# A change to a kernel

A Trainium2 kernel in Tile. Each change is traced through the code before it is run; then its result is given, and at the end why.

## The inputs

From the reference program:

~~~python
D_MODEL = 1024
BATCH = 1
SEQ = 1024
DEPTH = 1
CHUNK = 64
MLSTM_HEADS = 8
MLSTM_HEAD_DIM = D_MODEL // MLSTM_HEADS
MLSTM_WIDTH = MLSTM_HEADS * MLSTM_HEAD_DIM
MLSTM_CONV = 4
GATE_SOFT_CAP = 15.0
HGRN_HEADS = 8
HGRN_EXPAND = D_MODEL // HGRN_HEADS
HGRN_HEAD_DIM = D_MODEL // HGRN_HEADS
HGRN_KEY_WIDTH = HGRN_HEADS * HGRN_EXPAND
HGRN_WIDTH = HGRN_HEADS * HGRN_HEAD_DIM
HGRN_BLOCK = 16
D_FF = 2816
FFN_CONV = 3
RMS_EPS = 1e-6
NEG_BIG = -1e30
PROJ_COLS = (2 * MLSTM_WIDTH, MLSTM_WIDTH, MLSTM_WIDTH, MLSTM_HEADS, MLSTM_HEADS,
             HGRN_KEY_WIDTH, HGRN_KEY_WIDTH, HGRN_WIDTH, HGRN_WIDTH, D_MODEL, D_MODEL)
PROJ_WIDTH = sum(PROJ_COLS)
OFF_MLSTM_F = 4 * MLSTM_WIDTH + MLSTM_HEADS
kernel_name = 'hybrid_mlstm_hgrn2_convffn_adaln'
_first_inputs = setup_inputs
_narrow_inputs = setup_inputs
~~~

The reference program's inputs, by name, type and shape:

~~~text
x: float32 [1, 1024, 1024]
c: float32 [1, 1024]
ada_w: float32 [1, 1024, 6144]
ada_b: float32 [1, 6144]
mix_norm_w: float32 [1, 1024]
in_w: float32 [1, 1024, 10256]
in_b: float32 [1, 10256]
mlstm_conv_w: float32 [1, 4, 2048]
mlstm_conv_b: float32 [1, 2048]
mlstm_norm_w: float32 [1, 1024]
hgrn_lower_bounds: float32 [1, 1024]
hgrn_norm_w: float32 [1, 1024]
out_w: float32 [1, 1024, 1024]
ffn_norm_w: float32 [1, 1024]
ffn_up_w: float32 [1, 1024, 5632]
ffn_conv_w: float32 [1, 3, 5632]
ffn_conv_b: float32 [1, 5632]
ffn_down_w: float32 [1, 2816, 1024]
final_norm_w: float32 [1024]
~~~

## The kernel

This version passes the check below. Parts that the changes do not touch are left out, as marked.

~~~python
import heapq
from contextlib import ExitStack
import concourse.bass as bass
import concourse.tile as tile
from concourse import mybir
from concourse._compat import with_exitstack
F32 = mybir.dt.float32
F32R = mybir.dt.float32r
U8 = mybir.dt.uint8
AF = mybir.ActivationFunctionType
OP = mybir.AluOpType
P = 128
D = 1024
S = 1024
NT = S // P
KD = D // P
NH = 8
DFF = 2816
NF = DFF // P
# ... lines 20 to 22 left out
OFF_Q, OFF_K, OFF_V, OFF_O, OFF_I = 0, 1024, 2048, 3072, 4096
OFF_HQ, OFF_HF, OFF_HV, OFF_HG, OFF_GA, OFF_GB = 4112, 5136, 6160, 7184, 8208, 9232
# ... lines 25 to 27 left out
NJ = NF // 2
# ... lines 29 to 34 left out
FR0 = 1
AT1 = 5
AT = 6
LO = 4
DN0 = 150
DNPACE = 16
FR = 14
# ... lines 42 to 51 left out
def trunk(ctx, tc, x, c, ada_w, ada_b, mix_norm_w, in_w, in_b, mlstm_conv_w, mlstm_conv_b,
# ... lines 53 to 55 left out
    PE, ACT, DVE, POOL, SP = nc.tensor, nc.scalar, nc.vector, nc.gpsimd, nc.sync
    PSUM = bass.MemoryType.PSUM
    ctx.enter_context(tc.manual_schedule())
    consts = ctx.enter_context(tc.tile_pool(name="consts", bufs=1))
    hpool = ctx.enter_context(tc.tile_pool(name="hpool", bufs=1))
    wpool = ctx.enter_context(tc.tile_pool(name="wpool", bufs=RING))
    small = ctx.enter_context(tc.tile_pool(name="small", bufs=2))
    vso = ctx.enter_context(tc.tile_pool(name="vso", bufs=1))
    vv = ctx.enter_context(tc.tile_pool(name="vv", bufs=1))
    mm = ctx.enter_context(tc.tile_pool(name="mm", bufs=4, space=PSUM))
# ... lines 66 to 76 left out
    zd = [[tc.dram_tile([P, D], F32, name=f"zdram{j}_{i}") for i in range(4)] for j in range(NJ)]
    x2d, out2d = x[0], out[0]
    inw, upw, downw, outw, adaw = in_w[0], ffn_up_w[0], ffn_down_w[0], out_w[0], ada_w[0]
    def mm_bank():
        return mm.tile([P, 512], F32, name="mmb")
    def sd_bank():
        return sd.tile([P, 512], F32, name="sdb")
    clock = {"slot": 0, "seq": 0}
    tasks = []
    def spawn(gen, delay=0):
        clock["seq"] += 1
        heapq.heappush(tasks, (clock["slot"] + delay, clock["seq"], gen))
    def step():
        due, _, gen = heapq.heappop(tasks)
# ... lines 91 to 94 left out
    def tick():
        clock["slot"] += 1
        while tasks and tasks[0][0] <= clock["slot"]:
            step()
    def force(cond):
        while not cond():
            step()
# ... lines 102 to 107 left out
    def run(gen):
        for _ in gen:
            tick()
    ident = consts.tile([P, P], F32, name="ident")
    ones = consts.tile([P, P], F32, name="ones")
# ... lines 113 to 116 left out
    POOL.affine_select(out=ident, in_=ident, compare_op=OP.not_equal, fill=1.0, base=0,
                       pattern=[[-1, P]], channel_multiplier=1)
# ... lines 119 to 126 left out
    def rows_to_cols(dst, r, n):
        ps = sd_bank()
        PE.transpose(ps[:, :n], r[:n, :], ident[:n, :n])
        DVE.tensor_copy(dst, ps[:, :n])
    def rstd_into(dst, ms, scale):
        n = dst.shape[-1]
        DVE.tensor_scalar(dst, ms, scale, EPS, op0=OP.mult, op1=OP.add)
        POOL.tensor_tensor(out=dst, in0=dst, in1=nhalf[:, :n], op=OP.pow)
    hi_T = hpool.tile([P, KD, S], F32R, name="hiT")
    lo_T = hpool.tile([P, KD, S], F32R, name="loT")
    class Stream:
# ... lines 138 to 141 left out
        def add(self, srcs, k, n, ready=None):
            self.items.append((srcs, k, n, ready))
            self.wpos.append(len(self.items) - 1)
            return len(self.wpos) - 1
        def load(self):
            i = self.nload
            self.nload += 1
            srcs, k, n, ready = self.items[i]
            if ready is not None:
                force(ready)
            t = wpool.tile([P, WIDE], F32, name="wraw", bufs=RAW)
            v = t[:, :k * n].rearrange("p (k n) -> p k n", k=k)
            for lo, ln, src in srcs:
                SP.dma_start(out=v[:, :, lo:lo + ln], in_=src)
            self.raw[i] = t
        def split(self):
            self.split_hi()()
        def split_hi(self):
            i = self.nsplit
            self.nsplit += 1
            while self.nload <= i:
                self.load()
            _, k, n, _ = self.items[i]
            t = self.raw.pop(i)[:, :k * n]
            hi = wpool.tile([P, WIDE], F32R, name="whi")
            lo = wpool.tile([P, WIDE], F32R, name="wlo")
            ACT.activation(hi[:, :k * n], t, AF.Copy)
            self.parts[i] = (hi[:, :k * n].rearrange("p (k n) -> p k n", k=k),
                             lo[:, :k * n].rearrange("p (k n) -> p k n", k=k))
            def split_lo(eng=DVE):
                eng.tensor_tensor(out=lo[:, :k * n], in0=t, in1=hi[:, :k * n].bitcast(F32),
                                  op=OP.subtract)
            return split_lo
        def ahead(self, w):
            w = min(w + RING, len(self.wpos) - 1)
            last = self.wpos[w]
# ... lines 178 to 187 left out
        def get(self, w):
            if self.wpos[w] not in self.parts:
                self.ahead(w - RING)
            return self.parts[self.wpos[w]]
    st = Stream()
    def col_src(wm, col, n):
        return wm.rearrange("(k p) n -> p k n", p=P)[:, :, col:col + n]
    def tok_items(wm, col, extra=None):
# ... lines 196 to 206 left out
    def tok_block(items, evac, ncols=512, before=None, seq=tuple(range(NT)), after=None):
        segs = [(0, 512)] if ncols == 512 else [(0, 264), (264, 264)]
        for t in seq:
            if before is not None:
                before(t)
            ps = [mm_bank() for _ in segs]
            ts = slice(t * P, (t + 1) * P)
            for k in range(KD):
                whi, wlo = st.get(items[k // 2])
                for a, w in ((hi_T, whi), (hi_T, wlo), (lo_T, whi)):
                    for b, (o, n) in zip(ps, segs):
                        PE.matmul(b[:, :n], lhsT=a[:, k, ts], rhs=w[:, k % 2, o:o + n],
                                  start=(k == 0 and a is hi_T and w is whi),
                                  stop=(k == KD - 1 and a is lo_T))
                if k % 2 == 1 and t == seq[-1]:
                    if after is not None:
                        after(k // 2)
                    else:
                        st.after(items[k // 2], DEFER * (k // 2))
                if k < KD - 1:
                    yield
            evac(t, ps)
            yield
    def feat_half(item, half):
        whi, wlo = st.get(item)
        ps = mm_bank()
# ... lines 233 to 242 left out
        for half in range(2):
# ... lines 244 to 248 left out
    plan = {}
    modc = consts.tile([P, 16], F32, name="modc")
    cs = consts.tile([P, KD], F32, name="csil")
    def ada_rest():
        def load(i):
            blk, q = divmod(i, 4)
            t = ev.tile([P, 2, 256], F32, name="araw")
            SP.dma_start(out=t, in_=col_src(adaw, 2 * D + blk * 256, 256)[:, 2 * q:2 * q + 2, :])
            return t
        nxt = load(0)
        for blk in range(16):
            a = ev.tile([P, 256], F32, name="adaacc", bufs=1)
            for q in range(4):
                cur = nxt
                if blk * 4 + q < 63:
                    nxt = load(blk * 4 + q + 1)
                yield APACE
                for kk in range(2):
                    col = cs[:, q * 2 + kk:q * 2 + kk + 1]
                    if q == 0 and kk == 0:
                        DVE.tensor_scalar(a, cur[:, kk, :], col, None, op0=OP.mult)
                    else:
                        DVE.scalar_tensor_tensor(a, cur[:, kk, :], col, a, op0=OP.mult, op1=OP.add)
            yield APACE
            vec, part = divmod(blk, 4)
            ps = sd_bank()
            if vec in (0, 3):
                PE.matmul(ps[:, :256], lhsT=ones, rhs=a, start=True, stop=True)
                DVE.tensor_copy(a[0:1, :], ps[0:1, :256])
                SP.dma_start(out=gate_dram[vec // 3:vec // 3 + 1, part * 256:part * 256 + 256], in_=a[0:1, :])
            else:
                for j in range(2):
                    PE.matmul(ps[:, j:j + 1], lhsT=a[:, j * P:(j + 1) * P], rhs=ones[:, 0:1],
                              start=True, stop=True)
                o = (vec - 1) * 8 + part * 2
                DVE.tensor_copy(modc[:, o:o + 2], ps[:, 0:2])
        ada_done.append(1)
    ada_done = []
    def dn_combine():
        for j in range(NJ):
            r = pw.tile([P, 2, D], F32, name="dnr")
            for i in range(2):
                f = 2 * j + i
                SP.dma_start(out=r[:, i, :], in_=downw[f * P:(f + 1) * P, :])
            yield DNPACE
            while not dn_ok:
                yield 4
            b11, b12, b21, b22 = (r[:, i, n * 512:n * 512 + 512] for i in range(2) for n in range(2))
            combine(POOL, b11, b12, b11)
            combine(POOL, b12, b22, b12)
            yield 12
            while not dn_ok:
                yield 4
            combine(POOL, b22, b22, b11)
            combine(POOL, b21, b21, b22)
            yield 10
            SP.dma_start(out=td[j], in_=r)
            yield 10
        dn_done.append(1)
    dn_ok, dn_done = [], []
    def combine(eng, o, x, y, op=OP.subtract):
        eng.tensor_tensor(out=o, in0=x, in1=y, op=op)
# ... lines 311 to 315 left out
    for g in range(2):
        for kind, ov, oo, og in (("A", OFF_V, OFF_O, OFF_GA), ("B", OFF_HV, OFF_HG, OFF_GB)):
            first = kind == "A" and g == 0
# ... lines 319 to 335 left out
    gmix = consts.tile([P, KD], F32, name="gmix")
    smix = consts.tile([P, 16], F32, name="smix")
    gff = consts.tile([P, KD], F32, name="gff")
    sff = consts.tile([P, KD], F32, name="sff")
    def transposed(src, hf):
        ps = sd_bank()
        for j in range(4):
            PE.transpose(ps[:, j * P:(j + 1) * P], src[:, (hf * 4 + j) * P:(hf * 4 + j + 1) * P], ident)
        return ps.rearrange("p (j t) -> p j t", j=4)
    def modulate(t, d, gain, shift, pvs, eng=(ACT, DVE), hfs=(0, 1)):
        ts = slice(t * P, (t + 1) * P)
        for hf in hfs:
            ks = slice(hf * 4, hf * 4 + 4)
            for j in range(4):
                k = hf * 4 + j
                if eng[hf] is ACT:
                    ACT.activation(d[:, k, :], pvs[hf][:, j, :], AF.Identity, bias=shift[:, k:k + 1],
                                   scale=gain[:, k:k + 1])
                else:
                    DVE.tensor_scalar(d[:, k, :], pvs[hf][:, j, :], gain[:, k:k + 1], shift[:, k:k + 1],
                                      op0=OP.mult, op1=OP.add)
            ACT.activation(hi_T[:, ks, ts], d[:, ks, :], AF.Copy)
    def modulate_lo(t, d, hfs=(0, 1)):
        ts = slice(t * P, (t + 1) * P)
        for hf in hfs:
            ks = slice(hf * 4, hf * 4 + 4)
            DVE.tensor_tensor(out=lo_T[:, ks, ts], in0=d[:, ks, :], in1=hi_T[:, ks, ts].bitcast(F32),
                              op=OP.subtract)
    def bias_tile(off, extra=None):
        b = ev.tile([P, 528], F32, name="bias")
        ACT.dma_start(out=b[:, :512], in_=bcast_row(in_b, off, 512))
        if extra is not None:
            ACT.dma_start(out=b[:, 512:528], in_=bcast_row(in_b, extra, 16))
        return b
# ... lines 370 to 374 left out
    def v_evac(v, bias, first):
        def f(t, ps):
            b3 = bias[:, :512].rearrange("p (h d) -> p h d", h=4)
            if not first:
                DVE.tensor_add(v[:, t, :, 0:P], ps[0].rearrange("p (h d) -> p h d", h=4), b3)
                return
            DVE.tensor_add(v[:, t, 0:2, 0:P], ps[0][:, :256].rearrange("p (h d) -> p h d", h=2),
                           b3[:, 0:2])
            DVE.tensor_add(v[:, t, 2, 0:8], ps[0][:, 256:264], bias[:, 256:264])
            DVE.tensor_add(v[:, t, 2, 8:P], ps[1][:, 0:120], bias[:, 264:384])
            DVE.tensor_add(v[:, t, 3, 0:P], ps[1][:, 120:248], bias[:, 384:512])
            DVE.tensor_add(gpre[:, t, :], ps[1][:, 248:264], bias[:, 512:528])
        return f
    def small_columns():
# ... lines 389 to 396 left out
        for i, (_, dst) in enumerate(jobs):
# ... lines 398 to 411 left out
        POOL.affine_select(out=negm, in_=negm, compare_op=OP.is_ge, fill=NEG, base=0,
                           pattern=[[1, P]], channel_multiplier=-1)
# ... lines 414 to 424 left out
        for i, m in enumerate((2, 8, 32)):
# ... lines 426 to 428 left out
            between(mf[:, 0:96].rearrange("p (b q j) -> p b q j", q=3, j=m),
                    ones[:, 0:96].rearrange("p (b q j) -> p b q j", q=3, j=m), 4 * m,
                    (nb, [[-m, 3], [0, m]]), 0, m)
            between(mf[:, 96:128].rearrange("p (b j) -> p b j", j=m),
                    ones[:, 0:32].rearrange("p (b j) -> p b j", j=m), 4 * m, (nb, [[0, m]]), m, m)
            between(mf[:, 128:192].rearrange("p (b j) -> p b j", j=2 * m),
                    ones[:, 0:64].rearrange("p (b j) -> p b j", j=2 * m), 4 * m, (nb, [[0, 2 * m]]), 0, m)
            POOL.tensor_copy(lmask[:, 64 + i * 192:256 + i * 192], mf[:, 0:192])
    def gate_math(tmp):
# ... lines 438 to 441 left out
        POOL.affine_select(out=triu, in_=ones, compare_op=OP.is_ge, fill=0.0, base=0,
                           pattern=[[1, P]], channel_multiplier=-1)
        ACT.activation(th, gpre, AF.Tanh, scale=1.0 / CAP)
        DVE.tensor_scalar(li, th[:, :, 0:8], CAP, None, op0=OP.mult)
        ACT.activation(e, th[:, :, 8:16], AF.Exp, scale=-CAP)
        DVE.tensor_scalar(u, e, 1.0, None, op0=OP.add)
        ACT.activation(lf, u, AF.Ln)
        DVE.scalar_tensor_tensor(w, u, 1.0, e, op0=OP.subtract, op1=OP.subtract)
# ... lines 450 to 453 left out
        pb = sd_bank()
        lf2 = lf.rearrange("p t h -> p (t h)")
        PE.matmul(pb[:, 0:64], lhsT=triu, rhs=lf2, start=True, stop=True)
        pl = sd_bank()
        PE.matmul(pl[:, 0:64], lhsT=ones, rhs=lf2, start=True, stop=True)
# ... lines 459 to 465 left out
        ACT.activation(ebl.rearrange("p t h -> p (t h)"), pl[:, 0:64], AF.Exp)
        yield 4
        pt = sd_bank()
        PE.transpose(pt[0:64, 0:P], bc, ident)
        bt = tmp[0:64, 512:640]
        DVE.tensor_copy(bt, pt[0:64, 0:P])
        ACT.dma_start(out=bc_dram, in_=bt)
    def xload(sp, t, q):
        xt = sp.tile([P, D], F32, name="xt0", bufs=4)
        q.dma_start(out=xt, in_=x2d[t * P:(t + 1) * P, :])
        return xt
    def xsquare(xt, junk):
        s = small.tile([P, 2], F32, name="xss", bufs=4)
        ACT.activation(junk, xt, AF.Square, accum_out=s[:, 0:1])
        return s
    def xT_tile(sp):
        return sp.tile([P, KD, P], F32, name="xT", bufs=3)
    def xscale(xt, s):
        rstd_into(s[:, 1:2], s[:, 0:1], 1.0 / D)
        DVE.tensor_scalar(xt, xt, s[:, 1:2], None, op0=OP.mult)
    with tc.tile_pool(name="start", bufs=1) as sp:
        r0 = sp.tile([P, P], F32, name="r0")
        r1 = sp.tile([P, P], F32, name="r1")
# ... lines 489 to 583 stand in the diff
        return hd.tile(shape, dt, name=tag, bufs=2 if tag in ("q", "k") else 1)
    bq = lambda j: bcols[:, j:j + 1]
    convw = lambda tap, j: bcols[:, 48 + tap * 16 + j:49 + tap * 16 + j]
    def conv_head(j, scale, dst):
        pre = hdt([P, 1028], "pre")
        POOL.memset(pre[:, 0:3], 0.0)
        acc = hdt([P, 1028], "acc")
        def work(half):
            hs = slice(half * 512, half * 512 + 512)
            o = half * 512
            for tap in range(3):
                DVE.scalar_tensor_tensor(acc[:, hs], pre[:, o + tap:o + tap + 512], convw(tap, j),
                                         acc[:, hs], op0=OP.mult, op1=OP.add)
                if tap < 2:
                    yield 1
            ACT.activation(dst[:, hs], acc[:, hs], AF.Sigmoid)
            yield 2
            DVE.scalar_tensor_tensor(dst[:, hs], acc[:, hs], scale, dst[:, hs], op0=OP.mult, op1=OP.mult)
        def f(half, ps):
            o = half * 512
            ACT.activation(pre[:, 3 + o:515 + o], ps, AF.Identity, bias=bq(j))
            ACT.activation(acc[:, o:o + 512], ps, AF.Identity, bias=cb3[:, j:j + 1], scale=convw(3, j))
            spawn(work(half), 1)
        return f
    CG = ((0, 1, 2), (3, 4, 5), (6, 7))
    side_done = set()
    def out_mult(so, inited, hl, c0, n, src):
        i = 0
        while i < n:
            is_in = (hl, c0 + i) in inited
            j = i
            while j < n and ((hl, c0 + j) in inited) == is_in:
                inited.add((hl, c0 + j))
                j += 1
            sv = so[:, c0 + i:c0 + j, hl * P:(hl + 1) * P]
            if is_in:
                DVE.tensor_mul(sv, sv, src[:, i:j])
            else:
                DVE.tensor_copy(sv, src[:, i:j])
            i = j
    def mlstm_side(key, prev, hl, h, qx, k, R, prev_fin, inited, ss, den, a):
        while (prev is not None and prev not in side_done) or not (prev_fin is None or prev_fin):
# ... lines 626 to 631 left out
        q, qt = qx[:, 0:S], qx[:, S:2 * S]
        ACT.activation(qt, row2, AF.Exp)
        POOL.tensor_tensor(out=row, in0=row, in1=negm.unsqueeze(1).to_broadcast([P, NT, P]), op=OP.add)
        yield 4
        POOL.tensor_tensor(out=qt, in0=qt, in1=q, op=OP.mult)
        kt = hdt([P, NT, P], "kt")
        for b in range(2):
            ps = sd_bank()
# ... lines 640 to 671 left out
        for cg in CG:
# ... lines 673 to 679 left out
            pv = ps[:, :n * 129].rearrange("p (t d) -> p t d", t=n)
# ... lines 681 to 687 left out
    def hq_evac(h, qx):
        def f(half, ps):
            d = qx.rearrange("p (t x) -> p t x", t=NT)[:, half * 4:half * 4 + 4, 0:P]
            pv = ps.rearrange("p (t x) -> p t x", t=4)
# ... lines 692 to 699 left out
    def hgrn_side(key, prev, hl, h, qx, f, R, prev_fin, inited, ss, a):
        yield 1
        while (prev is not None and prev not in side_done) or not (prev_fin is None or prev_fin):
# ... lines 703 to 708 left out
        for hf in range(2):
# ... lines 710 to 759 left out
        for hf, h in enumerate(halves):
# ... lines 761 to 821 left out
        for b in range(2):
# ... lines 823 to 829 left out
            pv = ps.rearrange("p (t d) -> p t d", t=4)
# ... lines 831 to 837 left out
    def gate_evac(so, inited, bias, silu):
        def f(t, ps):
# ... lines 840 to 846 left out
            while hl < 4:
# ... lines 848 to 853 left out
                dst = g if is_in else so[:, t, :]
# ... lines 855 to 868 left out
        DVE.scalar_tensor_tensor(den, den, 1.0, r, op0=OP.max, op1=OP.max)
# ... lines 870 to 874 left out
    def split_cols(ps, hf, t):
        ts = slice(t * P, (t + 1) * P)
        pv = ps.rearrange("p (j t) -> p j t", j=4)
        hv = hi_T[:, hf * 4:hf * 4 + 4, ts]
        ACT.activation(hv, pv, AF.Copy)
        DVE.tensor_tensor(out=lo_T[:, hf * 4:hf * 4 + 4, ts], in0=pv, in1=hv.bitcast(F32),
                          op=OP.subtract)
    yt_done = set()
    def gate_row(i, vec, gv, gb):
        SP.dma_start(out=gv, in_=bass.AP(tensor=gate_dram.tensor, offset=gate_dram.offset + i * D,
                                         ap=[[0, P], [1, D]]))
        SP.dma_start(out=gb, in_=bcast_row(ada_b, vec * D, D))
        POOL.tensor_tensor(out=gv, in0=gv, in1=gb, op=OP.add)
        return gv
    def mix_round(g, kind, v, prev_fin):
        A = kind == "A"
        first = A and g == 0
        last = not A and g == 1
# ... lines 893 to 916 left out
        if not first:
# ... lines 918 to 922 left out
            b1 = bias_tile((OFF_V if A else OFF_HV) + g * 512)
# ... lines 924 to 937 left out
        nrm = ev.tile([P, 528], F32, name="bias")[:, :512]
# ... lines 939 to 942 left out
        def fin_load(t):
            rows = slice(t * P, (t + 1) * P)
# ... lines 945 to 953 left out
        def fin_scale(t):
            rows = slice(t * P, (t + 1) * P)
# ... lines 956 to 1026 left out
        ACT.activation(junk, src, AF.Square, accum_out=ss1[:, n, t:t + 1])
    def o_evac(n, seq):
        xts, at = {}, {t: i for i, t in enumerate(seq)}
        def xload(t):
            xt = hdt([P, 1028], "pre" if at[t] % 2 else "acc")
            SP.dma_start(out=xt[:, :512], in_=x2d[t * P:(t + 1) * P, n * 512:n * 512 + 512])
            xn = None
            if n == 1:
                xn = hdt([P, S], "row" if at[t] % 2 else "kt")
                SP.dma_start(out=xn[:, :512], in_=x1_dram[t][:, :512])
            xts[t] = xt, xn
        def f(t, ps):
# ... lines 1039 to 1042 left out
            xt, xn = xts[t]
# ... lines 1044 to 1059 left out
    fz = fzs.enter_context(tc.tile_pool(name="fz", bufs=1, side="right", reuse_waits="tile"))
# ... lines 1061 to 1083 left out
        modulate(t, d, gff, sff, [transposed(xn, hf) for hf in range(2)])
        SP.dma_start(out=h2_dram[:, :, t * P:t * P + P], in_=d)
# ... lines 1086 to 1096 left out
        DVE.tensor_tensor(out=l, in0=src, in1=h.bitcast(F32), op=OP.subtract)
# ... lines 1098 to 1123 left out
    def s1_chain():
# ... lines 1125 to 1129 left out
        for k in range(4):
            yield from s1_build(k)
# ... lines 1132 to 1134 left out
        s_chained.append(1)
    s_chained = []
    uraw, tmps, parts = {}, {}, {}
    def up_load(f):
        r = []
        for j in (f, NF + f):
            w = wpool.tile([P, WIDE], F32, name="wraw", bufs=RAW)[:, :KD * P]
            w = w.rearrange("p (k n) -> p k n", k=KD)
            SP.dma_start(out=w, in_=col_src(upw, j * P, P))
            r.append(w)
# ... lines 1145 to 1154 left out
    def two(h, l, src):
        ACT.activation(h, src, AF.Copy)
        DVE.tensor_tensor(out=l, in0=src, in1=h.bitcast(F32), op=OP.subtract)
        return h, l
    def ring(name):
        return wpool.tile([P, WIDE], F32R, name=name)[:, :KD * P].rearrange("p (k n) -> p k n", k=KD)
    def up_split(f, what):
        if what == "d":
            parts[f, what] = two(fz.tile([P, 4, P], F32R, name="whd"),
                                 fz.tile([P, 4, P], F32R, name="wld"), tmps[f][1])
        else:
            src = tmps[f][0] if what == "b" else uraw[f]["ac".index(what)]
            parts[f, what] = two(ring("whi"), ring("wlo"), src)
    def early(kp):
        up_split(kp // 2, "ac"[kp % 2])
    up_load(0)
    up_load(1)
    run(tok_block(plan["out", 1], o_evac(1, range(NT)), after=early))
    fw = lambda tap, j: fcols[:, tap * 44 + j:tap * 44 + j + 1]
    fb = lambda j: fcols[:, 132 + j:133 + j]
    banks = {}
    def up_mm(f, bank, what, half, a, first=False, last=False):
        wh, wl = (w[:, half * 4:half * 4 + 4, :] for w in parts[f, what])
        ah, al = quarter[a]
        for k in range(4):
            for i, (w, x) in enumerate(((wh, ah), (wh, al), (wl, ah))):
                PE.matmul(bank, lhsT=w[:, k, :], rhs=x[:, k, :], start=first and k == 0 and i == 0,
# ... lines 1182 to 1188 stand in the diff
        for tap in range(2):
            o = h * 512 + tap
            DVE.scalar_tensor_tensor(acc, pre[:, o:o + 512], fw(tap, j), acc, op0=OP.mult, op1=OP.add)
    def conv0(acc, src, j):
        ACT.activation(acc, src, AF.Identity, bias=fb(j), scale=fw(2, j))
    def gate(f, pg, cg, h, acc, src):
        conv0(acc, src, f)
        yield G[0]
        taps(pg, acc, f, h)
        yield G[1]
        if h == 0:
            cg.append(up.tile([P, S], F32, name="cg", bufs=2))
        ACT.activation(cg[0][:, half(h)], acc, AF.Sigmoid)
        yield G[2]
        DVE.tensor_mul(cg[0][:, half(h)], acc, cg[0][:, half(h)])
        gated.add((f, h))
    def value(f, cv, cg, pv, h, acc):
        taps(pv, acc, NF + f, h)
        yield G[3]
        while (f, h) not in gated:
            yield 1
        if h == 0:
            cv.append(up.tile([P, S], F32, name="cv", bufs=2))
        DVE.tensor_mul(cv[0][:, half(h)], acc, cg[0][:, half(h)])
    def store(f, cv):
# ... lines 1214 to 1219 stand in the diff
        s4 = up.tile([P, 512], F32, name="s4z")
        yield 1
        combine(POOL, s12[:, 0], z0[:, half(1)], z1[:, half(1)], OP.add)
        combine(POOL, z0[:, half(1)], z0[:, half(0)], z0[:, half(1)])
# ... lines 1224 to 1231 stand in the diff
        z_done.add(j)
    def conv_tiles(f):
        return vpg[f % 2], vpv[0], [], []
    def up_plain(f):
        nb = mm_bank if f % 2 == 0 else sd_bank
        g0, g1, v0, v1 = (nb() for _ in range(4))
        if f == 0:
            for what, bank in (("a", g0), ("c", v0)):
                yield from up_mm(f, bank, what, 0, "a11", first=True)
                yield from up_mm(f, bank, what, 1, "a12", last=True)
            open_up()
        pg, pv, cg, cv = conv_tiles(f)
        lastp = f == NPL - 1
        if lastp:
            yield from up_mm(f, g1, "a", 0, "a21", first=True)
            yield from up_mm(f, v1, "c", 0, "a21", first=True)
            spawn(s1_chain(), 1)
        for h, g, v in ((0, g0, v0), (1, g1, v1)):
            tok = "a%d" % (h + 1)
            if f + h and (h == 0 or not lastp):
                yield from up_mm(f, g, "a", 0, tok + "1", first=True)
            if f + h:
                yield from up_mm(f, g, "a", 1, tok + "2", last=True)
            ACT.activation(body(pg, h), g, AF.Copy)
            spawn(gate(f, pg, cg, h, g, g), 1)
            if f + h and (h == 0 or not lastp):
                yield from up_mm(f, v, "c", 0, tok + "1", first=True)
            if f + h:
                yield from up_mm(f, v, "c", 1, tok + "2", last=True)
            ACT.activation(body(pv, h), v, AF.Copy)
            conv0(v, v, NF + f)
            def fin(h=h, v=v):
                yield from value(f, cv, cg, pv, h, v)
                if h == 1:
                    yield from store(f, cv)
            spawn(fin(), 4)
    def snapped(bank):
        r = up.tile([P, 512], F32, name="sn", bufs=4)
        ACT.activation(r, bank, AF.Copy)
        return r
    def up_strassen(f):
        nb = mm_bank if f % 2 == 0 else sd_bank
        x, y, w, u = (nb() for _ in range(4))
        pg, pv, cg, cv = conv_tiles(f)
        yield from up_mm(f, x, "a", 0, "a11", first=True)
        s1 = snapped(x)
        yield from up_mm(f, y, "a", 1, "a12", first=True, last=True)
        DVE.tensor_add(body(pg, 0), s1, y)
        spawn(gate(f, pg, cg, 0, y, body(pg, 0)), G[4])
        force(lambda: bool(s_chained))
        yield from up_mm(f, x, "b", 1, "s2")
        s2 = snapped(x)
        yield from up_mm(f, w, "c", 0, "s3", first=True)
        s7 = snapped(w)
        force(lambda: len(s_chained) == 2)
        yield from up_mm(f, x, "b", 0, "s1")
        s4 = snapped(x)
        def val1():
            POOL.tensor_tensor(out=body(pv, 1), in0=s4, in1=s7, op=OP.add)
            yield 5
            conv0(u, body(pv, 1), NF + f)
        spawn(val1(), 1)
        yield from up_mm(f, w, "d", 0, "a22", last=True)
        DVE.tensor_add(body(pg, 1), s2, w)
        spawn(gate(f, pg, cg, 1, w, body(pg, 1)), G[4])
        if f + 1 < NF:
            later(2, up_split, f + 1, "d")
        yield from up_mm(f, x, "c", 1, "s4", last=True)
        ACT.activation(body(pv, 0), x, AF.Copy)
        conv0(x, x, NF + f)
        def fin():
            yield 3
            yield from value(f, cv, cg, pv, 0, x)
            yield 1
            yield from value(f, cv, cg, pv, 1, u)
            yield from store(f, cv)
        spawn(fin(), 1)
    def prep(f):
# ... lines 1310 to 1322 left out
                up_split(f, "c")
                if f == NPL:
                    yield 1
                    up_split(f, "d")
        spawn(g(), 1)
    vpg, vpv = [], []
    def open_up():
        nonlocal up
        force(lambda: len(h2_done) == NT)
        hds.close()
        up = hds.enter_context(tc.tile_pool(name="up", bufs=1, reuse_waits="tile"))
        vpg.extend(up.tile([P, 1028], F32, name="pg%d" % i) for i in range(2))
        vpv.append(up.tile([P, 1028], F32, name="pv"))
        for r in vpg + vpv:
            DVE.memset(r[:, 0:2], 0.0)
        spawn(s_chain(), 1)
    def z_item(j, i, n):
        return zd[j][i][:, n * 512:n * 512 + 512].unsqueeze(1)
    def t_item(j, i, n):
        return td[j][:, i, n * 512:n * 512 + 512].unsqueeze(1)
    def d_item(j, i, n):
        f = 2 * j + i
        return downw[f * P:(f + 1) * P, n * 512:n * 512 + 512].unsqueeze(1)
    phases = ((0, 0, d_item, 0, 0), (1, 0, d_item, 1, 0), (2, 1, t_item, 1, 1), (0, 1, t_item, 0, 1),
# ... lines 1347 to 1353 stand in the diff
            if f + 1 >= 2:
                prep(f + 1)
        else:
            for d in (1, 2, 3, 4):
                later(d, st.load)
            for d in (10, 16, 24):
                later(d, st.split)
        run(up_plain(f) if f < NPL else up_strassen(f))
    xb = [mm_bank() for _ in range(4)]
    def down_mm(w, bank, t, first=False, last=False):
        h, l = st.get(w)
        ts = slice(t * P, t * P + P)
        for i, (a, b) in enumerate(((h, h), (h, l), (l, h))):
            PE.matmul(bank, lhsT=a[:, 0, ts], rhs=b[:, 0, 512:1024], start=first and i == 0,
                      stop=last and i == 2, skip_group_check=True)
    def down_phase(ws, bk, first, last, hold=0):
        n = NJ - hold
        for j in range(n):
            for t in range(4):
                down_mm(ws[j], bk[t], t, first and j == 0, last and j == NJ - 1)
                if t < 3:
                    yield
            st.ahead(ws[j])
            yield
        for t in range(4) if hold else ():
            for j in range(n, NJ):
                down_mm(ws[j], bk[t], t, False, last and j == NJ - 1)
                if j < NJ - 1:
# ... lines 1382 to 1384 left out
    run(down_phase(steps[0], xb, True, False))
    force(lambda: len(z_done) == NJ)
# ... lines 1387 to 1390 left out
    xo = dz.tile([P, NT, D], F32, name="xo")
    fnw = dz.tile([P, D], F32, name="fnw")
    gb = dz.tile([P, D], F32, name="gb")
    def rows():
        ACT.dma_start(out=fnw, in_=bcast_row(final_norm_w, 0, D))
        gates["f"] = gate_row(1, 5, dy.tile([P, D], F32, name="gf"), gb)
        yield 9
        for t in range(NT):
            SP.dma_start(out=xo[:, t, :], in_=x1_dram[t])
            yield 9
    def snapshot(name, bk):
        s = dy.tile([P, 4, 512], F32, name=name)
        for t in range(4):
            ACT.activation(s[:, t, :], bk[t], AF.Copy)
        return s
    def add_out(t, n, c):
        r = slice(n * 512, n * 512 + 512)
        POOL.tensor_tensor(out=c, in0=c, in1=gates["f"][:, r], op=OP.mult)
        POOL.tensor_tensor(out=xo[:, t, r], in0=xo[:, t, r], in1=c, op=OP.add)
        yield 8
        square(n, t, xo[:, t, r], c)
    def final(t, lag, end=False):
        DVE.tensor_add(rs1[:, t:t + 1], ss1[:, 0, t:t + 1], ss1[:, 1, t:t + 1])
        rstd_into(rs1[:, t:t + 1], rs1[:, t:t + 1], 1.0 / D)
        yield lag
        for n in range(2):
            r = slice(n * 512, n * 512 + 512)
            if n == t // 4:
                ACT.activation(xo[:, t, r], xo[:, t, r], AF.Copy, scale=rs1[:, t:t + 1])
            else:
                DVE.scalar_tensor_tensor(xo[:, t, r], xo[:, t, r], rs1[:, t:t + 1], fnw[:, r],
                                         op0=OP.mult, op1=OP.mult)
            if end:
                (ACT, SP)[n].dma_start(out=out2d[t * P:(t + 1) * P, r], in_=xo[:, t, r])
        if not end:
            SP.dma_start(out=out2d[t * P:(t + 1) * P, :], in_=xo[:, t, :])
    def finish_last(t):
        r = slice(512, 1024)
# ... lines 1429 to 1431 left out
        spawn(final(t, 2 if t < 3 else 1, t == 3), 3 if t < 3 else 1)
    def gain(t):
        r = slice(t // 4 * 512, t // 4 * 512 + 512)
        POOL.tensor_tensor(out=xo[:, t, r], in0=xo[:, t, r], in1=fnw[:, r], op=OP.mult)
    def g_c11():
        for t in range(4):
            DVE.tensor_add(s1[:, t, :], s1[:, t, :], yb[t])
        for t in range(4):
            yield from add_out(t, 0, s1[:, t, :])
            yield 3
            gain(t)
    def g_c22():
        for t in range(4):
            POOL.tensor_tensor(out=s4[:, t, :], in0=s4[:, t, :], in1=s7[:, t, :], op=OP.add)
            yield from add_out(t + 4, 1, s4[:, t, :])
            yield 3
            gain(t + 4)
    def g_s2():
        for t in range(4):
            c = s2[:, t, :]
            POOL.tensor_tensor(out=c, in0=c, in1=gates["f"][:, :512], op=OP.mult)
            POOL.tensor_tensor(out=xo[:, t + 4, :512], in0=xo[:, t + 4, :512], in1=c, op=OP.add)
            yield 5
    def g_c21():
# ... lines 1456 to 1462 stand in the diff
            DVE.tensor_add(xo[:, t + 4, :512], xo[:, t + 4, :512], c)
            spawn(one(t), 4 + 3 * t)
            yield 2
    spawn(rows(), 1)
    s1 = snapshot("sa", xb)
    yb = [sd_bank() for _ in range(4)]
    run(down_phase(steps[1], yb, True, True))
    spawn(g_c11(), 1)
    run(down_phase(steps[2], xb, False, False))
    s2 = snapshot("sb", xb)
    wb = [sd_bank() for _ in range(4)]
    run(down_phase(steps[3], wb, True, False))
    s7 = snapshot("sc", wb)
    spawn(g_s2(), 1)
    run(down_phase(steps[4], xb, False, False))
    s4 = snapshot("sa", xb)
    spawn(g_c22(), 1)
    run(down_phase(steps[5], wb, False, True))
    spawn(g_c21(), 1)
    tail = dz.tile([P, 2, 512], F32, name="gb")
    run(down_phase(steps[6], xb, False, True, 4))
    force(lambda: not tasks)
_INS = ['x', 'c', 'ada_w', 'ada_b', 'mix_norm_w', 'in_w', 'in_b', 'mlstm_conv_w', 'mlstm_conv_b',
        'mlstm_norm_w', 'hgrn_lower_bounds', 'hgrn_norm_w', 'out_w', 'ffn_norm_w', 'ffn_up_w',
        'ffn_conv_w', 'ffn_conv_b', 'ffn_down_w', 'final_norm_w']
def kernel(**inputs):
# ... lines 1489 to 1491 left out
    from concourse import mybir as _mybir
    from concourse.bass_utils import run_bass_kernel_spmd as _run
# ... lines 1494 to 1496 left out
    for name in _INS:
        a = _np.ascontiguousarray(inputs[name])
        arrays[f"in_{name}_dram"] = a
        args.append(nc.dram_tensor(f"in_{name}_dram", a.shape, _mybir.dt.from_np(a.dtype),
                                   kind="ExternalInput").ap())
    args.append(nc.dram_tensor("out_0_dram", (1, S, D), _mybir.dt.float32, kind="ExternalOutput").ap())
# ... lines 1503 to 1506 left out
~~~

## The check

Each version is built for the chip and then run in the instruction-level simulator with its race detector on. The run must end, and the outputs must be finite and agree with the reference within bounds. A version can fail by a data race, a semaphore race, a deadlock, NaN or inf, wrong values, a read of memory that it has not written, or a refusal by the build. The simulator fills memory that was never written with NaN and refuses most reads of bytes that still belong to an earlier tile. Tile gives a tile its slot at its first write; tiles of one tag take their slots in the order in which the code first writes them, while other ready work may be reordered; a deadlock over slots is found when the kernel is built.

## Change 1, to the kernel above

~~~diff
--- before.py
+++ after.py
@@ -489,95 +489,217 @@
         p1 = sp.tile([P, 32], F32, name="p1")
         n0 = load_rows(SP, r0, [(c, 0, 8)])
         n1 = load_rows(ACT, r1, [(mix_norm_w, 0, 8), (ada_b, 0, 16)])
-        pms = [mm_bank(), mm_bank()]
         big = [vp.tile([P, 2, 2048], F32, name=n) for vp, n in ((vso, "so"), (vv, "v"))]
-        slot = lambda k: big[k // 2 % 2][:, k % 2, :]
+        fifth = sp.tile([P, 2048], F32, name="ada5")
+        wide = [big[i][:, k, :] for i in range(2) for k in range(2)] + [fifth]
+        slots = [w[:, n * D:n * D + D] for w in wide for n in range(2)]
         acc = sp.tile([P, 2048], F32, name="ada0")
-        def ada_load(k):
-            SP.dma_start(out=slot(k), in_=adaw[k * P:(k + 1) * P, 0:2048])
-        xts = [xload(sp, 0, SP)]
-        for k in range(4):
-            ada_load(k)
-        rows_to_cols(cs, r0, n0)
+        accs = [acc[:, n * D:n * D + D] for n in range(2)]
+        sides = lambda z: z.rearrange("p (v c) -> p v c", v=2)
+        slot = lambda hf, k: slots[(8 * hf + k) % 10]
+        def ada_load(hf, k):
+            SP.dma_start(out=sides(slot(hf, k)),
+                         in_=sides(adaw[k * P:(k + 1) * P, 0:2048])[:, :, hf * 512:hf * 512 + 512])
+        xts = []
+        ada_load(0, 0)
+        ada_load(0, 1)
+        xts.append(xload(sp, 0, SP))
+        for k in range(2, KD):
+            ada_load(0, k)
+        st.load()
+        xts.append(xload(sp, 1, SP))
+        st.load()
+        xts.append(xload(sp, 2, SP))
+        ada_load(1, 0)
+        ada_load(1, 1)
+        mb, sb = [mm_bank() for _ in range(4)], [sd_bank() for _ in range(4)]
+        def few_cols(dst, r, n, o):
+            PE.transpose(mb[3][:, o:o + n], r[:n, :], ident[:n, :n])
+            DVE.tensor_copy(dst, mb[3][:, o:o + n])
+        few_cols(cs, r0, n0, 0)
         csg = sp.tile([P, KD], F32, name="csg")
         ACT.activation(csg, cs, AF.Sigmoid)
         DVE.tensor_mul(cs, cs, csg)
-        pvs, dts = [], []
-        def x_front(t):
-            d = xT_tile(sp)
-            xscale(xts[t], xsquare(xts[t], d.rearrange("p k t -> p (k t)")))
-            dts.append(d)
-            pvs.append([transposed(xts[t], hf) for hf in range(2)])
-        def ada_cols(q):
-            for f in range(4 * q, 4 * q + 4):
-                PE.matmul(pms[q % 2][:, f:f + 1], lhsT=acc[:, f * P:(f + 1) * P], rhs=ones[:, 0:1],
-                          start=True, stop=True)
-        for k in range(KD):
-            if k == 0:
-                DVE.tensor_scalar(acc, slot(k), cs[:, 0:1], None, op0=OP.mult)
-            elif k < KD - 1:
-                DVE.scalar_tensor_tensor(acc, slot(k), cs[:, k:k + 1], acc, op0=OP.mult, op1=OP.add)
-            else:
-                for q in (0, 2, 1, 3):
-                    r = slice(q * 512, q * 512 + 512)
-                    DVE.scalar_tensor_tensor(acc[:, r], slot(k)[:, r], cs[:, k:k + 1], acc[:, r],
-                                             op0=OP.mult, op1=OP.add)
-                    ada_cols(q)
-            if k + 4 < KD:
-                ada_load(k + 4)
-            if k == 0:
-                x_front(0)
-                rows_to_cols(p1[:, :n1], r1, n1)
-        for _ in range(3):
-            st.load()
-        st.split_hi()(POOL)
-        st.split_hi()(POOL)
+        few_cols(p1[:, :n1], r1, n1, 64)
+        dts, pvs = [xT_tile(sp) for _ in range(3)], {}
+        def x_scale(t):
+            xscale(xts[t], xsquare(xts[t], dts[t].rearrange("p k t -> p (k t)")))
+        def ada_add(hf, k, first=False, parts=1):
+            n = 512 // parts
+            for i in range(parts):
+                o, x = (sides(z)[:, :, i * n:i * n + n] for z in (accs[hf], slot(hf, k)))
+                if first:
+                    DVE.tensor_scalar(o, x, cs[:, k:k + 1], None, op0=OP.mult)
+                else:
+                    DVE.scalar_tensor_tensor(o, x, cs[:, k:k + 1], o, op0=OP.mult, op1=OP.add)
+        def ada_row(k, first, last):
+            for v in range(2):
+                PE.matmul(rows[v][0:1, :], lhsT=cs[:, k:k + 1], rhs=slot(0, k)[:, v * 512:v * 512 + 512],
+                          start=first, stop=last)
+        def ada_cols(pm, w, rhs, ks, n=P, **kw):
+            for k in ks:
+                for v in range(2):
+                    o = v * 512 + k * P
+                    PE.matmul(pm[:, v * 4 + k:v * 4 + k + 1], lhsT=w[:n, o:o + P], rhs=rhs,
+                              skip_group_check=True, **kw)
+        def fold(hf, extra):
+            for v in range(2):
+                r = slice(8 + v * 8 + hf * 4, 12 + v * 8 + hf * 4)
+                DVE.tensor_add(p1[:, r], p1[:, r], extra[:, v * 4:v * 4 + 4])
+        def mix_cols(hf, pm, i):
+            ks = slice(hf * 4 + 2 * i, hf * 4 + 2 * i + 2)
+            sh = lambda o: slice(o + ks.start, o + ks.stop)
+            DVE.tensor_add(smix[:, ks], pm[:, 2 * i:2 * i + 2], p1[:, sh(8)])
+            DVE.tensor_add(smix[:, sh(8)], pm[:, 4 + 2 * i:6 + 2 * i], p1[:, sh(16)])
+            DVE.scalar_tensor_tensor(gmix[:, ks], smix[:, sh(8)], 1.0, p1[:, ks], op0=OP.add, op1=OP.mult)
+        def mod_part(t, ks, eng):
+            hf = ks[0] // 4
+            for k in ks:
+                o, pv = dts[t][:, k, :], pvs[t, hf][:, k % 4, :]
+                if eng is ACT:
+                    ACT.activation(o, pv, AF.Identity, bias=smix[:, k:k + 1], scale=gmix[:, k:k + 1])
+                else:
+                    DVE.tensor_scalar(o, pv, gmix[:, k:k + 1], smix[:, k:k + 1], op0=OP.mult, op1=OP.add)
+        def hi_part(t, ks):
+            r, ts = slice(ks[0], ks[-1] + 1), slice(t * P, (t + 1) * P)
+            ACT.activation(hi_T[:, r, ts], dts[t][:, r, :], AF.Copy)
+        def lo_part(t, ks):
+            r, ts = slice(ks[0], ks[-1] + 1), slice(t * P, (t + 1) * P)
+            DVE.tensor_tensor(out=lo_T[:, r, ts], in0=dts[t][:, r, :], in1=hi_T[:, r, ts].bitcast(F32),
+                              op=OP.subtract)
+        def turn(t, hf):
+            ps = sb[2 + t % 2]
+            for j in range(4):
+                o = (hf * 4 + j) * P
+                PE.transpose(ps[:, j * P:(j + 1) * P], xts[t][:, o:o + P], ident)
+            pvs[t, hf] = ps.rearrange("p (j t) -> p j t", j=4)
+        rows, pma, pmb = mb[0:2], mb[2], sb[3]
+        held = sb[0:2], mb[0:2], mb[2:4]
+        ada_add(0, 0, first=True)
+        ada_row(1, True, False)
+        ada_add(0, 2)
+        x_scale(0)
+        ada_row(3, False, False)
+        turn(0, 0)
+        ada_add(0, 4)
+        ada_row(5, False, True)
+        rowb = acc[0:1, D:2 * D]
+        for v in range(2):
+            ACT.activation(rowb[:, v * 512:v * 512 + 512], rows[v][0:1, :], AF.Copy)
+        ada_cols(pma[:, 64:72], rowb, ones[0:1, 0:1], range(4), n=1, start=True, stop=True)
+        ada_add(0, 6)
+        fold(0, pma[:, 64:72])
+        ada_add(0, 7, parts=2)
+        for i in range(2):
+            ada_cols(pma, accs[0], ones[:, 0:1], (2 * i, 2 * i + 1), start=True, stop=True)
+        for k in range(2, KD):
+            ada_load(1, k)
+        st.load()
+        st.load()
+        xts.append(xload(sp, 3, SP))
+        st.split_hi()()
+        x_scale(1)
+        turn(1, 0)
+        lo1 = st.split_hi()
+        lo1(POOL)
+        b1 = bias_tile(OFF_V, OFF_I)
+        quad = (range(4), range(4, 8))
+        def half_tile(t, hf):
+            ts = slice(t * P, (t + 1) * P)
+            for k in quad[hf]:
+                whi, wlo = st.get(plan["A", "v", 0][k // 2])
+                for x, w in ((hi_T, whi), (hi_T, wlo), (lo_T, whi)):
+                    for bk, o in zip(held[t], (0, 264)):
+                        PE.matmul(bk[:, :264], lhsT=x[:, k, ts], rhs=w[:, k % 2, o:o + 264],
+                                  start=(k == 0 and x is hi_T and w is whi),
+                                  stop=(k == KD - 1 and x is lo_T))
+                yield
+        def mod_all(t, hf):
+            mod_part(t, quad[hf], ACT)
+            hi_part(t, quad[hf])
+        def pairs(hf, pm, also):
+            work = half_tile(0, hf)
+            for i in range(2):
+                ks = (hf * 4 + 2 * i, hf * 4 + 2 * i + 1)
+                mix_cols(hf, pm, i)
+                mod_part(0, ks, DVE)
+                hi_part(0, ks)
+                lo_part(0, ks)
+                also[i]()
+                for _ in range(2):
+                    next(work)
+                    tick()
+        def next_tile():
+            mod_all(1, 0)
+            ada_add(1, 0, first=True)
+            lo_part(1, quad[0])
+        pairs(0, pma, (lambda: None, next_tile))
+        x_scale(2)
+        ada_add(1, 1)
+        turn(2, 0)
+        mod_all(2, 0)
+        ada_add(1, 2)
+        lo_part(2, quad[0])
+        run(half_tile(1, 0))
+        turn(0, 1)
+        for k in (3, 4, 6):
+            ada_add(1, k)
+        run(half_tile(2, 0))
+        ada_cols(pmb[:, 64:72], slot(1, 5), cs[:, 5:6], range(4), start=True, stop=True)
+        ada_add(1, 7, parts=2)
+        fold(1, pmb[:, 64:72])
         lo2 = st.split_hi()
-        xts += [xload(sp, t, SP) for t in (1, 2, 3)]
-        def mix_cols(i):
-            ks, fs = slice(i * 4, i * 4 + 4), slice(8 + i * 4, 12 + i * 4)
-            DVE.tensor_add(smix[:, ks], pms[i][:, ks], p1[:, 8 + i * 4:12 + i * 4])
-            DVE.tensor_add(smix[:, fs], pms[i][:, fs], p1[:, 16 + i * 4:20 + i * 4])
-            DVE.scalar_tensor_tensor(gmix[:, ks], smix[:, fs], 1.0, p1[:, ks], op0=OP.add, op1=OP.mult)
-        mod0 = lambda i: modulate(0, dts[0], gmix, smix, pvs[0], (DVE, ACT), (i,))
-        mix_cols(0)
-        mod0(0)
-        mix_cols(1)
-        mod0(1)
-        modulate_lo(0, dts[0], (0,))
         lo2()
-        s1 = xsquare(xts[1], acc[:, 0:D])
-        modulate_lo(0, dts[0], (1,))
         lo3 = st.split_hi()
-        xscale(xts[1], s1)
-        lo3()
+        for i in range(2):
+            ada_cols(pmb, accs[1], ones[:, 0:1], (2 * i, 2 * i + 1), start=True, stop=True)
         st.ahead(-1)
+        v_first = vv.tile([P, NT, 4, 129], F32, name="v")
+        POOL.memset(v_first[:, :, :, P:129], 1.0)
+        evac = v_evac(v_first, b1, True)
+        def last_pair():
+            turn(1, 1)
+            mod_all(1, 1)
+        pairs(1, pmb, (lo3, last_pair))
+        evac(0, held[0])
+        done_x = {0}
+        def ends():
+            for t in range(1, 3):
+                force(lambda: t in done_x)
+                yield from half_tile(t, 1)
+                evac(t, held[t])
+        def seconds():
+            lo_part(1, quad[1])
+            done_x.add(1)
+            yield 1
+            turn(2, 1)
+            mod_all(2, 1)
+            yield 2
+            lo_part(2, quad[1])
+            done_x.add(2)
         def late_x(t):
-            front = max(FR0, 8 * t - FR)
-            at = max(AT1, 8 * t - AT)
-            pre = 0 if t < 5 else 8 * t - 34
+            front = max(FR0, 8 * t - FR - 16)
+            at = max(AT1, 8 * t - AT - 16)
+            pre = 0 if t < 5 else max(4, 8 * t - 50)
             yield pre
             xt = xts[t] if t < 4 else xload(sp, t, ACT)
             yield front - pre
-            if t > 1:
-                xscale(xt, xsquare(xt, acc[:, t % 2 * D:t % 2 * D + D]))
+            xscale(xt, xsquare(xt, accs[t % 2]))
             yield at - front
             d = xT_tile(sp)
             modulate(t, d, gmix, smix, [transposed(xt, hf) for hf in range(2)])
             yield LO
             modulate_lo(t, d)
             done_x.add(t)
-        done_x = {0}
-        b1 = bias_tile(OFF_V, OFF_I)
-        v_first = vv.tile([P, NT, 4, 129], F32, name="v")
-        POOL.memset(v_first[:, :, :, P:129], 1.0)
-        for t in range(1, 8):
+        spawn(seconds())
+        for t in range(3, NT):
             spawn(late_x(t))
-        spawn(small_columns(), 46)
-        spawn(ada_rest(), 60)
-        spawn(dn_combine(), DN0)
-        run(tok_block(plan["A", "v", 0], v_evac(v_first, b1, True), 528,
-                      before=lambda t: force(lambda: t in done_x)))
+        spawn(small_columns(), 30)
+        spawn(ada_rest(), 44)
+        spawn(dn_combine(), DN0 - 16)
+        run(ends())
+        run(tok_block(plan["A", "v", 0], evac, 528, before=lambda t: force(lambda: t in done_x),
+                      seq=tuple(range(3, NT))))
     hds = ExitStack()
     hd = hds.enter_context(tc.tile_pool(name="hd", bufs=1))
     def hdt(shape, tag, dt=F32):
@@ -1182,7 +1304,7 @@
                           stop=last and k == 3 and i == 2, skip_group_check=True)
             yield
     up = None
-    zt, z_done, gated = {}, set(), set()
+    zt, z_done, z_first, gated = {}, set(), [], set()
     half = lambda h: slice(h * 512, h * 512 + 512)
     body = lambda pre, h: pre[:, 2 + h * 512:514 + h * 512]
     def taps(pre, acc, j, h):
@@ -1214,6 +1336,9 @@
         j, cv = f // 2, cv[0]
         if f % 2 == 0:
             zt[j] = cv
+            if j == NJ - 1:
+                SP.dma_start(out=zd[j][0][:, :512], in_=cv[:, half(0)])
+                z_first.append(1)
             return
         z0, z1 = zt[j], cv
         s12 = up.tile([P, 2, 512], F32, name="s12")
@@ -1224,8 +1349,9 @@
         yield 4
         combine(POOL, s12[:, 1], s12[:, 0], z0[:, half(0)])
         combine(POOL, s4, z1[:, half(0)], s12[:, 1])
-        yield 10 if f < NF - 1 else 24
-        SP.dma_start(out=zd[j][0], in_=z0)
+        yield 10
+        r = slice(0 if j < NJ - 1 else 512, S)
+        SP.dma_start(out=zd[j][0][:, r], in_=z0[:, r])
         SP.dma_start(out=zd[j][1], in_=z1)
         SP.dma_start(out=zd[j][2], in_=s12.rearrange("p a n -> p (a n)"))
         SP.dma_start(out=zd[j][3][:, :512], in_=s4)
@@ -1347,7 +1473,8 @@
               (2, 0, t_item, 0, 0), (1, 1, t_item, 1, 0), (3, 0, d_item, 1, 1))
     st = Stream()
     steps = [[st.add([(0, 512, z_item(j, zi, zn)), (512, 512, src(j, i, n))], 1, D,
-                     ready=lambda j=j: j in z_done) for j in range(NJ)] for zi, zn, src, i, n in phases]
+                     ready=lambda j=j, p=p: j in z_done or (p == 0 and z_first and j == NJ - 1))
+              for j in range(NJ)] for p, (zi, zn, src, i, n) in enumerate(phases)]
     for f in range(NF):
         if f + 1 < NF:
             up_load(f + 2) if f + 2 < NF else None
@@ -1456,7 +1583,7 @@
         def one(t):
             square(0, t + 4, xo[:, t + 4, :512], s2[:, t, :])
             yield 4
-            yield from final(t + 4, 4)
+            yield from final(t + 4, 7)
         for t in range(4):
             c = s2[:, t, :]
             DVE.tensor_mul(c, wb[t], gates["f"][:, :512])
~~~

### Trace

1. The diff, hunk by hunk.
 - Start block: `big` ("so", "v") and a new `fifth` are cut into ten 1024-wide slots. `acc` becomes `accs[0:2]`. All eight PSUM banks are taken as `mb[0:4]`, `sb[0:4]`. Tiles 0 to 2 are multiplied by `half_tile`, tiles 3 to 7 by `tok_block`. Task delays drop by 16.
 - `z_first` is a new list.
 - `store`: `zd[10][0][:, :512]` is written at f=20, the rest at f=21; a 24 yield becomes 10.
 - `steps`: phase 0, j=10 may load on `z_first`.
 - `one`: the lag of `final` goes from 4 to 7.

2. Ada slots. `slot(hf,k)` is `(8*hf+k)%10`, so hf 0 uses 0..7 and hf 1 uses 8, 9, 0, 1, 2, 3, 4, 5. `ada_load(1,0)` and `ada_load(1,1)` hit the unused `fifth`. The loads k=2..7 overwrite slots 0..5. The earlier readers are `ada_add` for k=0, 2, 4 and `ada_row` for 1, 3, 5, all issued before `for k in range(2, KD): ada_load(1, k)`. Tile orders each write after those reads. Slots 6 and 7 are not rewritten.

3. Is every k counted once? For hf 0, the adds are 0, 2, 4, 6, 7 and the rows are 1, 3, 5. For hf 1, the adds are 0, 1, 2, 3, 4, 6, 7 and `ada_cols(..., slot(1, 5), cs[:, 5:6], ...)` covers 5. Both sets are complete, and each has `first=True` at k=0. The row sums have `start` at 1 and `stop` at 5 in `mb[0]`, `mb[1]`, with nothing else in those banks between.

4. Row to columns. `rowb = acc[0:1, D:2 * D]` is written by ACT on both 512 halves, then each matmul has K=1, M=128, N=1, `lhsT=w[:1, o:o+P]`, rhs `ones[0:1, 0:1]`. The operands are SBUF F32, both at partition 0. Output column v*4+k of `pma[:, 64:72]` receives its 128 values. Only partition 0 of `rows` is read back, and that is written. `ada_add(1, 0, first=True)` overwrites `accs[1]` later, after PE's read by tracked WAR.

5. Repeated `start=True` in one bank: by the Trainium skill's PSUM page this clears written-bits over the bank and not data. Each column is a single start/stop matmul, so columns 0..7, 64..71 survive one another. PE and DVE use of the bank is serialized by Tile's bank tracking.

6. Indices. `fold` adds v=0 to p1 columns 8+hf*4 and v=1 to 16+hf*4, matching the ada_b rows. `mix_cols(0, pm, 1)`: ks=2:4, pm 2:4 with p1 10:12, pm 6:8 with p1 18:20, gain from p1 2:4. For hf=1, i=1, ks=6:8, with p1 14:16 and 22:24. Correct.

7. Bank reuse. `held` is sb[0:2], mb[0:2], mb[2:4]. `rows` (mb[0:2]) is drained before `half_tile(1,0)`. `pma` (mb[2]) has its last read in `pairs(0, ...)`, before `half_tile(2,0)`. sb[2] carries turn(0,0), turn(2,0), turn(0,1), turn(2,1); each is consumed by its `mod_part` before the next turn. sb[3] carries turn(1,0), then `pmb`, then turn(1,1) inside `last_pair`, which runs after `mix_cols(1, pmb, 1)`. Groups left open between the two halves of a tile sit in banks no other matmul writes. Closed.

8. Weight parts: does a matmul read a `wlo` before its write? `pairs(0)` runs k=0..3, items 0 and 1, whose lows are issued by `st.split_hi()()` and `lo1(POOL)`. `pairs(1)`, i=0 runs k=4,5 with item 2, after `lo2()`. i=1 runs k=6,7 with item 3, after `lo3` ran as `also[0]`. Closed. `st.ahead(-1)` now precedes `lo3()`. Its body is partly left out, but a raw load waiting there sits on SP, and `lo3` on DVE waits for no later SP work. Four loads precede the first split; `up_load(0)` and `up_load(1)` also hold four "wraw" tiles at once.

9. Input coverage. Tile 1 first half: `next_tile` issues modulation, hi and lo after both `mix_cols(0, ...)`. Tile 2 first half: `mod_all(2, 0)`, `lo_part`. Second halves: `ends` forces `t in done_x`, and `seconds`, the earliest-spawned task, issues `lo_part(1, quad[1])` and later `lo_part(2, quad[1])` before adding.

10. Rings. xT has three buffers, `dts[0..2]`. late_x(3) takes a fourth at delay 5, after the last read of `dts[0]` in `pairs(1)`; t=4 at 10 and t=5 at 18 follow the last reads of `dts[1]` and `dts[2]`. xt0 has four. t=4 loads over xts[0], last read by turn(0,1); t=5 over xts[1], last read by turn(1,1); t=6 at 4 over xts[2], read by turn(2,1) at about 1.

11. Is t=7 too early? `pre = max(4, 56-50) = 6`, reusing xts[3], whose transposes come at delay 5 (0, then 1, then 4). That is one tick of margin. If a missing scheduler line swapped them, the load would be on ACT and its release on PE, whose transposes wait on the earlier DVE scaling. The late sd banks come from sb tiles whose last use is already issued: `evac(0, ...)`, `mod_all(1, 1)`, and turn(2,1)'s consumer.

12. `v_first` takes the "v" slot at the memset. `big[1]` holds slots 4..7; the last reads are `ada_add(1, 6)` and `ada_add(1, 7, parts=2)`, both issued earlier. Space: `fifth` adds 8 KiB in the start pool; the full total cannot be formed because pool lines are left out.

13. Task times: `ends` takes 8 ticks, tiles 3..7 take 40, 48 in all against 64, so the delays reduced by 16 keep their place. Tile 5 begins at 24, with late_x(5) finishing near 22; `force` covers any lag.

14. `store`. At f=20, j=10=NJ-1, half 0 of cv is final, since `store` follows both `value` calls. At f=21 `combine` overwrites only `z0[:, half(1)]`; half 0 is only read. The remaining DMA has r=512:1024, so the two writes together cover the row. Phase 0 is `(0, 0, d_item, 0, 0)`, so `z_item` reads `[:, :512]`, exactly the early bytes, after their traced write. Phase 3 reads half 1 and still needs `z_done`. The shorter yield leaves POOL-to-SP dependencies tracked.

15. `final(t + 4, 7)` only delays the last scaling, which needs `gain(t+4)` from the earlier `g_c22`; more lag keeps that order. `force(lambda: not tasks)` drains it.

16. No fault found. The riskiest new access is the tile-1 and tile-2 accumulation spread over banks that also served as `rows`, `pma` and `few_cols` scratch; `pairs(0, pma, ...)` before `run(half_tile(1, 0))` closes it. Remaining doubt lies in the unseen space total and the ring constants. The forecast is that the version passes.

Verdict before the run: it passes the check (chance of passing: 87 in 100).

### Result

The version passed the check.

## Why change 1 passed

A near version deadlocked:

~~~text
DeadlockException: Deadlock detected!
Tile mmb_418 (needed by I-420, InstMatmult from kernel.py::607) is waiting for a slot of tag 'mmb' (without tag= or offset=, a tile's tag is its name) of pool 'mm' (bufs=4); all of that tag's slots are held by mmb_332, mmb_333, mmb_383, mmb_384.
Tile wraw_502 (needed by I-503, InstDMACopy from kernel.py::155) is waiting for a slot of tag 'wraw' (without tag= or offset=, a tile's tag is its name) of pool 'wpool' (bufs=4); all of that tag's slots are held by wraw_293, wraw_496, wraw_498, wraw_500.
If the tiles on a line above must be live at the same time, raise bufs= for their tag or give some of them another tag.
[cut]
~~~

From that version to this one (the hunks that bear on the fault; 6 others are left out):

~~~diff
--- before.py
+++ after.py
@@ -514,9 +513,13 @@
         ada_load(1, 0)
         ada_load(1, 1)
-        rows_to_cols(cs, r0, n0)
+        mb, sb = [mm_bank() for _ in range(4)], [sd_bank() for _ in range(4)]
+        def few_cols(dst, r, n, o):
+            PE.transpose(mb[3][:, o:o + n], r[:n, :], ident[:n, :n])
+            DVE.tensor_copy(dst, mb[3][:, o:o + n])
+        few_cols(cs, r0, n0, 0)
         csg = sp.tile([P, KD], F32, name="csg")
         ACT.activation(csg, cs, AF.Sigmoid)
         DVE.tensor_mul(cs, cs, csg)
-        rows_to_cols(p1[:, :n1], r1, n1)
+        few_cols(p1[:, :n1], r1, n1, 64)
         dts, pvs = [xT_tile(sp) for _ in range(3)], {}
         def x_scale(t):
@@ -562,7 +569,11 @@
                               op=OP.subtract)
         def turn(t, hf):
-            pvs[t, hf] = transposed(xts[t], hf)
-        rows = [mm_bank(), mm_bank()]
-        pma = mm_bank()
+            ps = sb[2 + t % 2]
+            for j in range(4):
+                o = (hf * 4 + j) * P
+                PE.transpose(ps[:, j * P:(j + 1) * P], xts[t][:, o:o + P], ident)
+            pvs[t, hf] = ps.rearrange("p (j t) -> p j t", j=4)
+        rows, pma, pmb = mb[0:2], mb[2], sb[3]
+        held = sb[0:2], mb[0:2], mb[2:4]
         ada_add(0, 0, first=True)
         ada_row(1, True, False)
@@ -612,9 +618,21 @@
             mod_part(t, quad[hf], ACT)
             hi_part(t, quad[hf])
-        held = {0: [mm_bank(), mm_bank()]}
-        mod_all(1, 0)
-        lo_part(1, quad[0])
-        ada_add(1, 0, first=True)
-        run(half_tile(0, 0))
+        def pairs(hf, pm, also):
+            work = half_tile(0, hf)
+            for i in range(2):
+                ks = (hf * 4 + 2 * i, hf * 4 + 2 * i + 1)
+                mix_cols(hf, pm, i)
+                mod_part(0, ks, DVE)
+                hi_part(0, ks)
+                lo_part(0, ks)
+                also[i]()
+                for _ in range(2):
+                    next(work)
+                    tick()
+        def next_tile():
+            mod_all(1, 0)
+            ada_add(1, 0, first=True)
+            lo_part(1, quad[0])
+        pairs(0, pma, (lambda: None, next_tile))
         x_scale(2)
         ada_add(1, 1)
@@ -623,41 +641,33 @@
         ada_add(1, 2)
         lo_part(2, quad[0])
-        held[1] = [mm_bank(), mm_bank()]
         run(half_tile(1, 0))
-        pmb = sd_bank()
         turn(0, 1)
         for k in (3, 4, 6):
             ada_add(1, k)
-        held[2] = [mm_bank(), mm_bank()]
         run(half_tile(2, 0))
-        ada_cols(pmb, slot(1, 5), cs[:, 5:6], range(4), start=True, stop=False)
+        ada_cols(pmb[:, 64:72], slot(1, 5), cs[:, 5:6], range(4), start=True, stop=True)
         ada_add(1, 7, parts=2)
+        fold(1, pmb[:, 64:72])
         lo2 = st.split_hi()
         lo2()
         lo3 = st.split_hi()
         for i in range(2):
-            ada_cols(pmb, accs[1], ones[:, 0:1], (2 * i, 2 * i + 1), start=False, stop=True)
-        for i in range(2):
-            ks = (4 + 2 * i, 5 + 2 * i)
-            mix_cols(1, pmb, i)
-            mod_part(0, ks, DVE)
-            hi_part(0, ks)
-            lo_part(0, ks)
-            if i == 0:
-                lo3()
-        turn(1, 1)
-        mod_all(1, 1)
+            ada_cols(pmb, accs[1], ones[:, 0:1], (2 * i, 2 * i + 1), start=True, stop=True)
+        st.ahead(-1)
         v_first = vv.tile([P, NT, 4, 129], F32, name="v")
         POOL.memset(v_first[:, :, :, P:129], 1.0)
         evac = v_evac(v_first, b1, True)
-        st.ahead(-1)
+        def last_pair():
+            turn(1, 1)
+            mod_all(1, 1)
+        pairs(1, pmb, (lo3, last_pair))
+        evac(0, held[0])
         done_x = {0}
         def ends():
-            for t in range(3):
+            for t in range(1, 3):
                 force(lambda: t in done_x)
                 yield from half_tile(t, 1)
                 evac(t, held[t])
         def seconds():
-            yield 1
             lo_part(1, quad[1])
             done_x.add(1)
~~~

The easiest place to break was PSUM. Three v tiles each keep two accumulator banks open from their first half (k 0 to 3) to their second (k 4 to 7), so six banks must be live at once. The passing code creates `mb` and `sb` once and shares them out: `held = sb[0:2], mb[0:2], mb[2:4]`. Only four of the six are "mmb". The scratch uses (`rows`, `pma`, `few_cols`, `turn`, `pmb`) borrow banks of these same tiles while no accumulation is open in them.

The near version took all six from `mm_bank()`: `held = {0: [mm_bank(), mm_bank()]}`, then `held[1]`, then `held[2]`. The message gives pool 'mm' `bufs=4` and shows four holders when mmb_418 is needed by an InstMatmult. Likely mmb_332 and mmb_333 are `held[0]`, mmb_383 and mmb_384 are `held[1]`, and mmb_418 is `held[2]`'s first bank. `held[0]` is released only after its evacuation in `ends()`, whose matmuls come after `half_tile(2, 0)` on PE in the written order that `tc.manual_schedule()` fixes, so the slot cannot come free. The wraw line is likely a consequence: weight loads queued behind splits and matmuls that never proceed.

The deciding rule is from the message: a tile waits for a slot of its tag, and here all four are held by tiles with later accesses.

On a chip. No chip run of this version is shown, and a pass in the simulator leaves that open.

The trace in hindsight. Step 7 decided it: it mapped `held` to `sb[0:2]`, `mb[0:2]`, `mb[2:4]` and checked that `rows` and `pma` are drained before their banks are reused. Step 11 added that later sd banks find their holders' last uses already issued. 

Recounting agrees: `ends` takes 8 ticks and tiles 3 to 7 take 40. Late fronts, pre values and the slot map (8 to 5 for the second half) also check.

Step 1's "all eight" banks rests on the left-out `sd` pool line, since the message confirms only four for 'mm'. Step 8's `ahead` body and step 12's space total also rested on left-out lines. The pass settles the space total and the doubt about ring constants for this build.

To carry over. When a change keeps several PSUM accumulations open across interleaved halves, count the tiles of each tag that are live between first write and last read against that tag's `bufs`, scratch banks included.
